# A change to a kernel

A Trainium2 kernel in raw Bass. Each change is traced through the code before it is run; then its result is given, and at the end why.

## The inputs

From the reference program:

~~~python
D_MODEL = 1024
BATCH = 1
SEQ = 256
DEPTH = 4
CHUNK = 64
QBLOCK = 128
ROPE_THETA = 10000.0
EPS = 1e-6
N_MIXERS = 3
N_A = (DEPTH + 2) // 3
N_B = (DEPTH + 1) // 3
N_C = DEPTH // 3
A_WIDTH = D_MODEL
CONV_WIDTH = 3
B_HEADS = 16
B_HEAD_DIM = 64
B_WIDTH = B_HEADS * B_HEAD_DIM
IDX_HEADS = 8
IDX_DIM = 64
IDX_ROPE_DIM = 32
TOPK_MAX = 256
B_IN_COLS = 4 * B_WIDTH + IDX_HEADS * IDX_DIM + IDX_DIM + IDX_HEADS
C_HEADS = 16
C_Q_LORA = 384
C_KV_LORA = 256
C_NOPE = 64
C_ROPE = 32
C_V = 64
C_QK = C_NOPE + C_ROPE
C_WIDTH = C_HEADS * C_V
C_IN_COLS = C_Q_LORA + C_KV_LORA + C_ROPE + C_WIDTH
DEPTH_2 = 2
N_MIXERS_2 = 2
EXPAND = 2
D_INNER = EXPAND * D_MODEL
POOL_WINDOWS = (2, 4, 8, 16)
N_POOL_GROUPS = len(POOL_WINDOWS)
POOL_GROUP_DIM = D_INNER // N_POOL_GROUPS
SB_HEADS = 16
SB_QK_DIM = 64
SB_V_DIM = D_INNER // SB_HEADS
SB_QK_WIDTH = SB_HEADS * SB_QK_DIM
Q_BLOCK = 128
RMS_EPS = 1e-6
N_POOL_LAYERS = (DEPTH_2 + 1) // 2
N_SB_LAYERS = DEPTH_2 // 2
def setup_inputs(seed=0):
    out = dict(first_inputs(seed))
    for name, value in second_inputs(seed + 1).items():
        if name != "x":
            out[name + "_2"] = value
    return out
def setup_inputs(seed=0):
    import zlib
    import numpy as np
    out = dict(_drawn_inputs(seed))
    spreads = {}
    factors = {'b_norm': 2.781,
     'b_q_norm': 8.0,
     'b_k_norm': 8.0,
     'c_norm': 8.0,
     'c_q_lat_norm': 8.0,
     'c_kv_lat_norm': 8.0,
     'c_q_norm': 8.0,
     'c_k_norm': 8.0,
     'norm_g_2': 4.042,
     'pool_scale_2': 7.192,
     'norm_f_2': 2.712}
    for name, (base, spread) in spreads.items():
        noise = np.random.default_rng([zlib.crc32(name.encode()), seed]).standard_normal(out[name].shape)
        drawn = base * np.exp(spread * noise) if base else spread * noise
        out[name] = __import__('jax').numpy.asarray(drawn.astype(out[name].dtype))
    for name, factor in factors.items():
        out[name] = (out[name] * factor).astype(out[name].dtype)
    return out
~~~

## The kernel

This version passes the check below. Parts that the changes do not touch are left out, as marked.

~~~python
from contextlib import ExitStack
import numpy as np
import concourse.bass as bass
from concourse import mybir
F32 = mybir.dt.float32
F32R = mybir.dt.float32r
I32 = mybir.dt.int32
ACT = mybir.ActivationFunctionType
ALU = mybir.AluOpType
ds = bass.ds
P = 128
D = 1024
T = 256
NK = D // P
NT = T // P
SLOT = 4096
EPS = 1e-6
NEG = -1.0e30
HIDDEN = -1.0e38
TAKEN = -3.0e38
TOPK = 64
HEADS = 16
W384 = 384
MAGIC = 12582912.0
TWO_PI = (6.28125, 0.0019350051879882812, float(np.float32(2 * np.pi - 6.28125 - 0.0019350051879882812)))
PI_SAFE = 3.1415925
A0, B0, C0, A1, P0, S0, END = 0, 10, 22, 36, 46, 62, 78
G_A, G_CW, G_CB, G_B, G_C, G_N2, G_NF = 0, 16, 64, 80, 88, 96, 112
G_QL, G_KVL, G_BQ, G_BK, G_CQ, G_CK, G_PS = 120, 123, 125, 126, 127, 128, 129
G_CK1 = 145
G_COLS = 146
C_ID, C_ONE, C_TRI, C_RB, C_RI, C_SEL1, C_SEL2, C_INV = 0, 128, 256, 384, 512, 640, 671, 701
C_COLS = 703
# ... lines 34 to 38 left out
    for col, block, half, used in ((C_RB, 64, 32, 64), (C_RI, 64, 16, 32)):
# ... lines 40 to 57 left out
    head_sel = np.repeat(np.eye(HEADS), 64, 1).astype(np.float32)
    return c, chunk, stick, count.reshape(1, 4 * T), head_sel
class Chain:
    def __init__(self, eng, sem):
        self.eng, self.sem, self.n, self.reg, self.per = eng, sem, 0, None, 0
    def value(self):
        return self.n if self.reg is None else self.reg * self.per + self.n
    def link(self, ins):
        self.n += 1
        ins.then_inc(self.sem, 1)
        self.eng.wait_ge(self.sem, self.value())
    def enter(self, reg, first, per):
        self.reg, self.per, self.n, self.start = reg, per, self.n - first * per, self.n
    def leave(self, trips):
        used = self.n + 0
        self.reg, self.n = None, self.start + trips * self.per
        return used
def build(nc, a, out):
    ctx = ExitStack()
    with ctx:
        base = [16512]
        def at(name, shape, dt, offset):
            return nc.alloc_sbuf_tensor_at(name, shape, dt, offset=offset)
        def put(name, shape, dt=F32):
            n = int(np.prod(shape[1:])) * 4
            offset = base[0]
            base[0] = (offset + n + 31) // 32 * 32
            return at(name, shape, dt, offset)
# ... lines 86 to 90 left out
        xh, xl = put("xh", [P, NK, T], F32R), put("xl", [P, NK, T], F32R)
        yh_at = base[0]
        yh, yl = put("yh", [P, NK, T], F32R), put("yl", [P, NK, T], F32R)
        sqx = at("sqx", [P, NK, T], F32, xh_at)
        sqy = at("sqy", [P, NK, T], F32, yh_at)
        arena_at = base[0]
        arena = put("arena", [P, 48, T])
        tile_bytes = 4 * T
        y2h = at("y2h", [P, NK, T], F32R, arena_at)
        y2l = at("y2l", [P, NK, T], F32R, arena_at + 8 * tile_bytes)
        pad = [at(f"pad{i}", [P, 4, T + 16], F32, arena_at + (16 + 5 * i) * tile_bytes) for i in range(3)]
        ph = at("ph", [P, 4, T], F32R, arena_at + 31 * tile_bytes)
        pl = at("pl", [P, 4, T], F32R, arena_at + 35 * tile_bytes)
        upad = at("upad", [P, T + 2], F32, arena_at + 18 * tile_bytes)
        xrow = at("xrow", [P, NT, D], F32, arena_at)
        grow = at("grow", [P, 2, P], F32, arena_at + 22 * tile_bytes)
        vB = at("vB", [P, NT, 1024], F32, arena_at + 16 * tile_bytes)
        vC = at("vC", [P, NT, 1024], F32, arena_at + 32 * tile_bytes)
        vS = at("vS", [P, NT, 2048], F32, arena_at + 16 * tile_bytes)
        score = at("score", [P, W384], F32, arena_at + 37 * tile_bytes)
        relu = [at(f"relu{i}", [P, W384], F32, arena_at + 37 * tile_bytes + 4 * W384 * (i + 1)) for i in range(2)]
        head_sel = at("head_sel", [HEADS, 64 * HEADS], F32, arena_at + 42 * tile_bytes)
        yrow = at("yrow", [P, NT, D], F32, arena_at + 16 * tile_bytes)
        count = at("count", [P, 4 * T], F32, arena_at + 43 * tile_bytes)
        cst = put("cst", [P, C_COLS])
        ident, ones, tri = (cst[:, c:c + P] for c in (C_ID, C_ONE, C_TRI))
        rotB, rotI = cst[:, C_RB:C_RB + P], cst[:, C_RI:C_RI + P]
        G = put("G", [P, G_COLS])
        table = put("table", [P, 4, T])
        mask = put("mask", [P, W384])
# ... lines 121 to 127 left out
        work = put("work", [P, 6, W384])
        ytmp = put("ytmp", [P, T])
        ropeA = work[:, 0:2, 0:T]
        assert base[0] <= 229344, base[0]
        acc = ctx.enter_context(nc.psum_tensor("acc", [P, 4, 512], F32))
        aux = ctx.enter_context(nc.psum_tensor("aux", [P, 4, 512], F32))
        sems = {}
        def sem(name):
            if name not in sems:
                sems[name] = ctx.enter_context(nc.semaphore(name))
            return sems[name]
# ... lines 139 to 142 left out
        def acc_tile(s, n):
            return acc[:, 2 * s + n // 2, (n % 2) * T:(n % 2) * T + T]
        def logit_buf(h):
            return work[:, (0, 1, 4)[h % 3], :], stat[:, h % 3, :]
        def aux_tile(n):
            return aux[:, n // 2, (n % 2) * T:(n % 2) * T + T]
# ... lines 149 to 156 left out
            shapes[first] = shapes[first + 1] = (4, 1024)
        for first in (P0 + 12, S0 + 12):
            for u in range(first, first + 4):
                shapes[u] = (4, 1024)
        def unit_shape(u):
            return shapes.get(u, (8, 512))
        def half_cut(u):
            k, c = unit_shape(u)
            return (k + 1) // 2 * c, k * c
        FILL = [(0, 0, 8), (1, 0, 8)] + [(f, 4 * half, 4) for f in range(2, 6) for half in range(2)]
        FILLED = (1, 2, 4, 6, 8, 10)
        def free_slot(eng, u):
            eng.wait_ge(lo_ready, 2 * u - 2)
        @block.sync
        def _(sp):
            def load(u, pieces):
                if u >= 2:
                    free_slot(sp, u)
                for dst, src in pieces:
                    sp.dma_start(dst, src).then_inc(landed[u % 2], 16)
            def slot(u, k, c):
                return raw[u % 2][:, 0:k * c].rearrange("p (k c) -> p k c", k=k)
            def rows(w, k0, k, c0, c):
                return w.rearrange("(k p) c -> p k c", p=P)[:, k0:k0 + k, c0:c0 + c]
            def plain(u, w, k0, c0):
                k, c = unit_shape(u)
                if k % 4 == 0:
                    cuts = [(i * k // 4, k // 4, 0, c) for i in range(4)]
                else:
                    cuts = [(0, k, i * c // 4, c // 4) for i in range(4)]
                load(u, [(slot(u, k, c)[:, ka:ka + kn, ca:ca + cn], rows(w, k0 + ka, kn, c0 + ca, cn))
                         for ka, kn, ca, cn in cuts])
            def conv_layer(u0, j):
                src = a["a_w_in"][j].rearrange("(k p) (s c) -> s p k c", p=P, s=4)
                def step(b, f, guard):
                    dst = slot(b, 8, 512)
                    if guard is not None:
                        sp.wait_ge(lo_ready, guard)
                    for s in range(4):
                        sp.dma_start(dst[:, :, s * P:s * P + P], src[s][:, :, ds(f * P, P)])\
                            .then_inc(landed[b], 16)
                if u0 == 0:
                    for b in range(2):
                        step(b, b, None)
                else:
                    for b in range(2):
                        step(b, b, 2 * (u0 + b) - 2)
                with sp.Fori(1, 4) as i:
                    for b in range(2):
                        step(b, i * 2 + b, i * 4 + 2 * (u0 + b) - 2)
                for h in range(2):
                    plain(u0 + 8 + h, a["a_w_out"][j], 4 * h, 0)
            sp.dma_start(cst[:, :], a["constants"]).then_inc(sem("cst_in"), 16)
            for t in range(NT):
                sp.dma_start(xrow[:, t, :], a["x"][0, t * P:(t + 1) * P, :]).then_inc(sem("x_in"), 16)
# ... lines 212 to 242 left out
                plain(S0 + 12 + h, a["sb_w_out_2"][0], 4 * h, 0)
            for t in range(NT):
                sp.wait_ge(sem("row_ready"), 2 * t + 2)
                sp.dma_start(out[0, t * P:(t + 1) * P, :], yrow[:, t, :]).then_inc(sem("stored"), 16)
            sp.wait_ge(sem("stored"), 16 * NT)
        @block.scalar
        def _(act):
            me = Chain(act, sem("act_chain"))
            A = nc.scalar.activation
            act.dma_start(table[:, 3, :].bitcast(I32), a["positions"].broadcast_to([P, T]))\
                .then_inc(sem("pos_in"), 16)
            act.dma_start(mask[:, :], a["chunk_mask"]).then_inc(sem("mask_in"), 16)
            act.dma_start(head_sel[:, :], a["head_sel"]).then_inc(sem("sel_in"), 16)
            act.wait_ge(sem("grow_clear"), 1)
            n = 0
            for col, name, c in ((G_A, "a_norm", 16), (G_CW, "a_conv_w", 48), (G_CB, "a_conv_b", 16),
                                 (G_B, "b_norm", 8), (G_C, "c_norm", 8), (G_N2, "norm_g_2", 16),
                                 (G_NF, "norm_f_2", 8), (G_QL, "c_q_lat_norm", 3), (G_KVL, "c_kv_lat_norm", 2)):
                act.dma_start(grow[col:col + c, 0, :], a[name].rearrange("(n c) -> n c", c=P))\
                    .then_inc(sem("grow_in"), 16)
            for half in range(2):
                act.dma_start(grow[G_BQ:G_BQ + 1, 0, 64 * half:64 * half + 64], a["b_q_norm"])\
                    .then_inc(sem("grow_in"), 16)
                act.dma_start(grow[G_BK:G_BK + 1, 0, 64 * half:64 * half + 64], a["b_k_norm"])\
                    .then_inc(sem("grow_in"), 16)
            act.dma_start(grow[G_CQ:G_CQ + 1, 0, 0:96], a["c_q_norm"]).then_inc(sem("grow_in"), 16)
            act.dma_start(grow[0:1, 1, 0:96], a["c_k_norm"]).then_inc(sem("grow_in"), 16)
            act.dma_start(grow[17:18, 1, 0:64], a["c_k_norm"][:, 0:64]).then_inc(sem("grow_in"), 16)
            act.dma_start(grow[1:17, 1, :], a["pool_scale_2"].rearrange("(n c) -> n c", c=P))\
                .then_inc(sem("grow_in"), 16)
            def split_half(b, lo, hi):
                A(whi[b][:, lo:hi], raw[b][:, lo:hi], ACT.Copy).then_inc(hi_ready, 1)
            def split(u, part=(0, 1)):
                cut, end = half_cut(u)
                if 0 in part:
                    act.wait_ge(landed[u % 2], 64 * (u // 2 + 1))
                    if u >= 2:
                        act.wait_ge(unit_done, u - 1)
                    split_half(u % 2, 0, cut)
                if 1 in part:
                    split_half(u % 2, cut, end)
            def renorm(m, gain):
                if gain is not None:
                    for n in range(NK):
                        act.wait_ge(sem("x_ready"), 4 * m + n // 2 + 1)
                        A(xh[:, n, :], xT[:, n, :], ACT.Copy, scale=G[:, gain + n:gain + n + 1])\
                            .then_inc(sem("xh_ready"), 1)
                for n in range(2):
                    act.wait_ge(sem("x_ready"), 4 * m + 2 * n + 2)
                    A(arena[:, 4 * n:4 * n + 4, :], xT[:, 4 * n:4 * n + 4, :], ACT.Square)\
                        .then_inc(sem("sq_ready"), 1)
            def root(m):
                act.wait_ge(sem("ms_ready"), m + 1)
                A(rT[:, 2:4], rT[:, 0:2], ACT.Sqrt).then_inc(sem("sd_ready"), 1)
            def y_high(count, dst, src):
                act.wait_ge(sem("y_ready"), count)
                A(dst, src, ACT.Copy).then_inc(sem("yh_ready"), 1)
            y_count = [0]
            def conv_layer(u0, m):
                cgS, zr, sz, yA = (arena[:, n, :] for n in (10, 12, 14, 17))
                def step(b, i, j, u):
                    act.wait_ge(unit_done, u + 1)
                    A(cgS, acc_tile(b, 1), ACT.Copy).then_inc(sem("cg_ready"), 1)
                    act.wait_ge(landed[b], i * 64 + 64 * (u0 // 2 + 2))
                    split_half(b, 0, SLOT // 2)
                    act.wait_ge(sem("zr_ready"), ky + j + 1)
                    A(sz, zr, ACT.Silu).then_inc(sem("sz_ready"), 1)
                    split_half(b, SLOT // 2, SLOT)
                    act.wait_ge(sem("y_ready"), y0 + j + 1)
                    A(yh[:, ds(j, 1), :], yA, ACT.Copy).then_inc(sem("yh_ready"), 1)
                y0 = y_count[0]
                ky = 0 if m == 0 else 8
                for b in range(2):
                    step(b, 0, b, u0 + b)
                with act.Fori(1, 4) as i:
                    for b in range(2):
                        step(b, i, i * 2 + b, i * 2 + (u0 + b))
                y_count[0] += 8
                split(u0 + 10)
# ... lines 322 to 327 left out
                act.wait_ge(sem("angle_ready"), n + 1)
# ... lines 329 to 334 left out
            def squares(dst, src, count):
                act.wait_ge(sem("qk_raw"), count)
                A(dst, src, ACT.Square).then_inc(sem("qk_sq"), 1)
            def head_root(count, buf):
                act.wait_ge(sem("hms_ready"), count)
                A(buf, buf, ACT.Sqrt).then_inc(sem("hsd_ready"), 1)
# ... lines 341 to 355 left out
            def values(v, u, n, s):
                act.wait_ge(unit_done, u + 1)
                for t in range(NT):
                    A(v[:, t, 512 * n:512 * n + 512], acc[:, 2 * s + t, :], ACT.Copy,
                      scale=rT[:, 4 + t:5 + t]).then_inc(sem("v_ready"), 1)
# ... lines 361 to 365 left out
            def silu(t, n, count):
                act.wait_ge(sem("z_raw"), count)
                A(arena[:, t:t + n, :], arena[:, t:t + n, :], ACT.Silu).then_inc(sem("z_ready"), 1)
# ... lines 369 to 474 left out
            for i in range(HEADS + 3):
# ... lines 476 to 490 left out
                    A(work[:, 4 + h % 2, :], work[:, h % 2, :], ACT.Exp).then_inc(sem("a_ready"), 1)
                if i in FILLED:
                    if f % 2:
                        silu(32 + 4 * (f // 2 + 1), 4, 9 + f // 2 + 1)
                        nc.scalar.preload_act_table_set("natural_log_exp_and_others")
                    split(S0 + 8 + f)
                if i >= 3:
                    h = i - 3
                    y_count[0] += 1
                    y_high(y_count[0], (yh if h < 8 else xh)[:, h % 8, :], ytmp[:, :])
            split(S0 + 14)
            split(S0 + 15)
            renorm(6, None)
            root(6)
            act.wait_ge(sem("rt_ready"), 7)
            for t in range(NT):
                for c in range(2):
                    act.wait_ge(sem("out_psum"), 2 * t + c + 1)
                    A(yrow[:, t, 512 * c:512 * c + 512], acc[:, 2 * t + c, :], ACT.Copy,
                      scale=rT[:, 4 + t:5 + t]).then_inc(sem("row_ready"), 1)
        @block.vector
        def _(dve):
            me = Chain(dve, sem("dve_chain"))
            V = nc.vector
            TT, TS, STT = V.tensor_tensor, V.tensor_scalar, V.scalar_tensor_tensor
            def split_half(b, lo, hi):
                TT(wlo[b][:, lo:hi], raw[b][:, lo:hi], whi[b][:, lo:hi].bitcast(F32), ALU.subtract)\
                    .then_inc(lo_ready, 1)
            def split(u):
                cut, end = half_cut(u)
                dve.wait_ge(hi_ready, 2 * u + 1)
                split_half(u % 2, 0, cut)
                dve.wait_ge(hi_ready, 2 * u + 2)
                split_half(u % 2, cut, end)
            def renorm(m, gain):
                if m == 0:
                    dve.wait_ge(sem("x_psum"), 1)
                for c in range(4):
                    if m:
                        if c < 3:
                            dve.wait_ge(sem("out_bank"), 3 * (m - 1) + c + 1)
                        else:
                            dve.wait_ge(unit_done, (A0, B0, C0, A1, P0, S0, END)[m])
                    dst = xT[:, 2 * c:2 * c + 2, :]
                    src = aux[:, c, :].rearrange("p (n t) -> p n t", n=2)
                    if m == 0:
                        V.tensor_copy(dst, src).then_inc(sem("x_ready"), 1)
                    else:
                        TT(dst, src, dst, ALU.add).then_inc(sem("x_ready"), 1)
                    if gain is None:
                        continue
                    for n in (2 * c, 2 * c + 1):
                        dve.wait_ge(sem("x_ready"), 4 * m + c + 1)
                        dve.wait_ge(sem("xh_ready"), 8 * m + n + 1)
                        STT(xl[:, n, :], xT[:, n, :], G[:, gain + n:gain + n + 1], xh[:, n, :].bitcast(F32),
                            ALU.mult, ALU.subtract).then_inc(sem("xl_ready"), 1)
            def newton(x, ms, t):
                me.link(TT(t, x, x, ALU.mult))
                me.link(STT(t, t, -0.5, ms, ALU.mult, ALU.mult))
                return STT(x, t, 1.5, x, ALU.add, ALU.mult)
            def factor(m, square=False, spread=True):
                dve.wait_ge(sem("ssq_done"), m + 1)
                TS(rT[:, 0:2], aux[:, 0, 0:2], 1.0 / D, EPS, ALU.mult, ALU.add).then_inc(sem("ms_ready"), 1)
                dve.wait_ge(sem("ms_ready"), m + 1)
                dve.wait_ge(sem("sd_ready"), m + 1)
                me.link(V.reciprocal(rT[:, 4:6], rT[:, 2:4]))
                newton(rT[:, 4:6], rT[:, 0:2], rT[:, 6:8]).then_inc(sem("rt_ready"), 1)
                if not spread:
                    return
                dve.wait_ge(sem("r_psum"), m + 1)
                me.link(V.tensor_copy(r[:, :], aux[:, 1, 0:T]))
                if square:
                    TT(r2[:, :], r[:, :], r[:, :], ALU.mult).then_inc(sem("r2_ready"), 1)
            def two(ap):
                return ap.rearrange("p (n t) -> p n t", n=2)
            rb = r[:, :].rearrange("p (n t) -> p n t", n=1).broadcast_to([P, 2, T])
            def take(u, t, name, scale=None, s=None):
                dve.wait_ge(unit_done, u + 1)
                for c in range(2):
                    src, dst = two(acc[:, 2 * (u % 2 if s is None else s) + c, :]), arena[:, t + 2 * c:t + 2 * c + 2, :]
                    if scale is None:
                        ins = TT(dst, src, rb, ALU.mult)
                    else:
                        ins = STT(dst, src, scale, rb, ALU.mult, ALU.mult)
                ins.then_inc(sem(name), 1)
            dve.wait_ge(sem("g_psum"), 1)
            me.link(V.tensor_copy(G[:, :], acc[:, 0, 0:G_COLS]))
            renorm(0, G_A)
            split(0)
            split(1)
            factor(0, square=True)
            def conv_layer(u0, j2, k):
                cgS, u0t, zr, bgr, sz, c1, g, yA = (arena[:, n, :] for n in (10, 11, 12, 13, 14, 15, 16, 17))
                w0 = G_CW + 24 * j2
                def col(n, j):
                    return G[:, ds(j + n, 1)]
                def step(b, j, u):
                    dve.wait_ge(unit_done, u + 1)
                    TT(zr, acc_tile(b, 3), r[:, :], ALU.mult).then_inc(sem("zr_ready"), 1)
                    dve.wait_ge(sem("cg_ready"), j + (8 * k + 1))
                    TT(u0t, cgS, acc_tile(b, 2), ALU.mult).then_inc(sem("u0_ready"), 1)
                    TT(bgr, acc_tile(b, 0), r[:, :], ALU.mult).then_inc(sem("acc_free"), 1)
                    dve.wait_ge(hi_ready, u * 2 + 5)
                    split_half(b, 0, SLOT // 2)
                    dve.wait_ge(sem("u_ready"), j + (8 * k + 1))
                    me.link(TS(c1, upad[:, 2:T + 2], col(w0 + 16, j), col(G_CB + 8 * j2, j), ALU.mult, ALU.add))
                    me.link(STT(c1, upad[:, 1:T + 1], col(w0 + 8, j), c1, ALU.mult, ALU.add))
                    me.link(STT(c1, upad[:, 0:T], col(w0, j), c1, ALU.mult, ALU.add))
                    dve.wait_ge(hi_ready, u * 2 + 6)
                    split_half(b, SLOT // 2, SLOT)
                    dve.wait_ge(sem("gate_ready"), j + (8 * k + 1))
                    TT(yA, c1, g, ALU.mult).then_inc(sem("y_ready"), 1)
                for b in range(2):
                    step(b, b, u0 + b)
                with dve.Fori(1, 4) as i:
                    me.enter(i, 1, 6)
                    for b in range(2):
                        step(b, i * 2 + b, i * 2 + (u0 + b))
                me.leave(3)
            conv_layer(A0, 0, 0)
            split(A0 + 10)
            dve.wait_ge(sem("pos_in"), 16)
            me.link(V.tensor_copy(arena[:, 0, :], table[:, 3, :].bitcast(I32)))
            for n in range(2):
                ang = arena[:, 1, :]
                me.link(TS(ang, arena[:, 0, :], cst[:, C_INV + n:C_INV + n + 1], None, ALU.mult))
                for s, quarter in ((0, 0.25), (1, 0.0)):
                    k_, w_ = arena[:, 2, :], work[:, 2 * n + s, 0:T]
                    me.link(TS(k_, ang, float(1 / (2 * np.pi)), quarter, ALU.mult, ALU.add))
                    me.link(TS(k_, k_, MAGIC, None, ALU.add))
                    me.link(TS(k_, k_, MAGIC, None, ALU.subtract))
                    me.link(STT(w_, k_, -TWO_PI[0], ang, ALU.mult, ALU.add))
                    me.link(STT(w_, k_, -TWO_PI[1], w_, ALU.mult, ALU.add))
                    me.link(STT(w_, k_, -TWO_PI[2], w_, ALU.mult, ALU.add))
                    if quarter:
                        me.link(TS(w_, w_, float(np.pi / 2), None, ALU.add))
                    TS(w_, w_, -PI_SAFE, PI_SAFE, ALU.max, ALU.min).then_inc(sem("angle_ready"), 1)
            renorm(1, G_B)
            split(B0 + 1)
            factor(1)
            take(B0, 32, "idx_raw")
            split(B0 + 2)
            u = B0 + 1
            dve.wait_ge(unit_done, u + 1)
            TT(arena[:, 36, :], acc_tile(1, 0), r[:, :], ALU.mult).then_inc(sem("idx_raw"), 1)
            for t in range(NT):
# ... lines 637 to 640 left out
            def rope_sin(rows, sin, b):
                n = rope_n[0]
                dve.wait_ge(sem("rot_psum"), n + 1)
                if n >= 2:
                    dve.wait_ge(sem("rope_done"), n - 1)
                TT(work[rows, 2 + n % 2, 0:T], aux[rows, 3, 0:T], sin[rows], ALU.mult)\
                    .then_inc(sem("sin_ready"), 1)
                rope_n[0] += 1
            ALL = slice(0, P)
# ... lines 650 to 671 left out
            def head_mean(count, buf, src, width):
                dve.wait_ge(sem("ssq_heads"), count)
                TS(buf, src, 1.0 / width, EPS, ALU.mult, ALU.add).then_inc(sem("hms_ready"), 1)
            def head_factor(n, sd, ms, t, src, width):
                dve.wait_ge(sem("hsd_ready"), n)
                me.link(V.reciprocal(sd, sd))
                me.link(TS(ms, src, 1.0 / width, EPS, ALU.mult, ALU.add))
                newton(sd, ms, t).then_inc(sem("hr_ready"), 1)
            head_mean(1, work[0:16, 4, 0:T], aux[0:16, 0, 0:T], 64)
            take(B0 + 4, 8, "qk_raw")
            split(B0 + 6)
            head_factor(1, work[0:16, 4, 0:T], r2[0:16, :], ytmp[0:16, :], aux[0:16, 0, 0:T], 64)
            def top64(lo, hi):
                s = score[:, lo:hi]
                me.link(STT(s, mask[:, lo:hi], HIDDEN / NEG, s, ALU.mult, ALU.add))
                for _ in range(TOPK // 8):
                    me.link(V.max(top8[:, :], s))
                    me.link(V.match_replace(s, top8[:, :], s, TAKEN))
                TS(pick[:, lo:hi], s, (HIDDEN + TAKEN) / 2, NEG, ALU.is_gt, ALU.mult).then_inc(sem("picked"), 1)
            top64(0, P)
            take(B0 + 5, 12, "qk_raw")
            split(B0 + 7)
            top64(P, W384)
            def norm_tile(n, tile, rows, gain):
                dve.wait_ge(sem("bc_psum"), n + 1)
                STT(tile, tile, G[rows, gain:gain + 1], aux[rows, 2, 0:T], ALU.mult, ALU.mult)\
                    .then_inc(sem("normed"), 1)
            def rope_group(tiles, rows, gain, sin, bc0, rot_rows):
                for i, tile in enumerate(tiles):
                    norm_tile(bc0 + i, tile, rows, gain)
                    if i:
                        rope_sin(rot_rows, sin, 0)
                rope_sin(rot_rows, sin, 0)
# ... lines 705 to 717 left out
            def gate(t, z0, bank, n):
                dve.wait_ge(sem("pv_done"), n)
                if gate_n[0]:
                    dve.wait_ge(sem("yl_ready"), gate_n[0])
                TT(ytmp[:, :], acc[:, bank, 0:T], arena[:, z0 + t, :], ALU.mult).then_inc(sem("y_ready"), 1)
                gate_n[0] += 1
            gate_n = [8]
# ... lines 725 to 785 left out
            def copy_heads(u, rows, t):
                dve.wait_ge(unit_done, u + 1)
                for c in range(2):
                    ins = V.tensor_copy(arena[rows, t + 2 * c:t + 2 * c + 2, :], two(acc[:, 2 * (u % 2) + c, :])[rows])
                ins.then_inc(sem("qk_raw"), 1)
# ... lines 791 to 833 left out
                    dve.wait_ge(sem("yl_ready"), 32 + g)
# ... lines 835 to 878 left out
            for i in range(HEADS + 3):
                if i < HEADS:
                    dve.wait_ge(sem("z_psum"), i + 1)
                    if i >= 2:
                        dve.wait_ge(sem("a_ready"), i - 1)
                    TT(work[:, i % 2, :], aux[:, i % 2, 0:W384], mask[:, :], ALU.add).then_inc(sem("zs_ready"), 1)
                if i in FILLED:
                    f = FILLED.index(i)
                    if f % 2:
                        take(S0 + 6 + f, 32 + 4 * (f // 2 + 1), "z_raw", s=1)
                if 1 <= i <= HEADS:
                    h = i - 1
                    dve.wait_ge(sem("ln_ready"), h + 1)
                    l = work[:, 2 + h % 2, :]
                    STT(l, work[:, h % 2, :], 0.0, l, ALU.max, ALU.add).then_inc(sem("sp_ready"), 1)
                    dve.wait_ge(sem("c_psum"), h + 1)
                    TT(work[:, h % 2, :], work[:, h % 2, :], aux[:, 2 + h % 2, 0:W384], ALU.subtract)\
# ... lines 896 to 898 left out
                if i >= 3:
                    h = i - 3
                    dve.wait_ge(sem("sb_pv"), h + 1)
                    dve.wait_ge(sem("z_ready"), 9 + h // 4)
                    dve.wait_ge(sem("yl_ready"), gate_n[0])
                    TT(ytmp[:, :], acc[:, h % 2, 0:T], arena[:, 32 + h, :], ALU.mult).then_inc(sem("y_ready"), 1)
                    gate_n[0] += 1
            split(S0 + 14)
            split(S0 + 15)
            renorm(6, None)
            for n in range(NK):
                dve.wait_ge(sem("x_ready"), 24 + n // 2 + 1)
                TS(arena[:, 8 + n, :], xT[:, n, :], G[:, G_NF + n:G_NF + n + 1], None, ALU.mult)\
                    .then_inc(sem("xg_ready"), 1)
            factor(6, spread=False)
        @block.gpsimd
        def _(pool):
            TT = nc.gpsimd.tensor_tensor
            me = Chain(pool, sem("pool_chain"))
            nc.gpsimd.memset(grow[:, :, :], 1.0).then_inc(sem("grow_clear"), 1)
            yl_n = [0]
            def y_low(dst, src, high):
                yl_n[0] += 1
                pool.wait_ge(sem("yh_ready"), yl_n[0])
                TT(dst, src, high.bitcast(F32), ALU.subtract).then_inc(sem("yl_ready"), 1)
            def conv_layer(k):
                cgS, u0t, zr, bgr, sz, c1, g, yA = (arena[:, n, :] for n in (10, 11, 12, 13, 14, 15, 16, 17))
                if k == 1:
                    pool.wait_ge(sem("x_ready"), 13)
                    pool.dma_start(count[:, :], a["counts"].broadcast_to([P, 4 * T])).then_inc(sem("count_in"), 16)
                me.link(nc.gpsimd.memset(upad[:, 0:2], 0.0))
                pool.wait_ge(sem("r2_ready"), k + 1)
                y0 = yl_n[0]
                with pool.Fori(0, 8) as j:
                    pool.wait_ge(sem("u0_ready"), j + (8 * k + 1))
                    TT(upad[:, 2:T + 2], u0t, r2[:, :], ALU.mult).then_inc(sem("u_ready"), 1)
                    pool.wait_ge(sem("acc_free"), j + (8 * k + 1))
                    pool.wait_ge(sem("sz_ready"), j + (8 * k + 1))
                    TT(g, bgr, sz, ALU.mult).then_inc(sem("gate_ready"), 1)
                    pool.wait_ge(sem("yh_ready"), j + (y0 + 1))
                    TT(yl[:, ds(j, 1), :], yA, yh[:, ds(j, 1), :].bitcast(F32), ALU.subtract)\
                        .then_inc(sem("yl_ready"), 1)
                yl_n[0] += 8
            conv_layer(0)
            rope_n = [0]
            def rope(tile, cos, rows, raw_sem, count):
                n = rope_n[0]
                pool.wait_ge(sem(raw_sem), count)
                if n >= 2:
                    pool.wait_ge(sem("rope_done"), n - 1)
                me.link(TT(ropeA[rows, n % 2, :], tile, cos[rows], ALU.mult))
                pool.wait_ge(sem("sin_ready"), n + 1)
                TT(tile, ropeA[rows, n % 2, :], work[rows, 2 + n % 2, 0:T], ALU.add).then_inc(sem("rope_done"), 1)
                rope_n[0] += 1
            ALL, K4, Q4 = slice(0, P), slice(64, 96), slice(0, 96)
            pool.wait_ge(sem("table_ready"), 4)
            for n in range(5):
                rope(arena[:, 32 + n, :], table[:, 2, :], ALL, "idx_raw", 1 if n < 4 else 2)
            for t in range(16):
                rope(arena[:, t, :], table[:, 0, :], ALL, "normed", t + 1)
            def attention_low():
                for t in range(NK):
                    y_low(yl[:, t, :], ytmp[:, :], yh[:, t, :])
            attention_low()
            rope(arena[K4, 39, :], table[:, 2, :], K4, "krg", 1)
            pool.wait_ge(sem("rope_done"), 22)
            nc.gpsimd.tensor_copy(arena[K4, 16:32, :], arena[K4, 39:40, :].broadcast_to([32, 16, T]))\
                .then_inc(sem("kr_spread"), 1)
# ... lines 967 to 969 left out
            conv_layer(1)
            pool.wait_ge(sem("x_ready"), 17)
            for i in range(3):
                ins = nc.gpsimd.memset(pad[i][:, :, 0:16], 0.0)
            ins.then_inc(sem("pad_clear"), 1)
            mid = slice(16, 16 + T)
            for g in range(4):
                pool.wait_ge(sem("ph_ready"), g + 1)
                TT(pl[:, :, :], pad[2][:, :, mid], ph[:, :, :].bitcast(F32), ALU.subtract).then_inc(sem("pl_ready"), 1)
                rows = slice(4 * (g % 2), 4 * (g % 2) + 4)
                hi, lo = (yh, yl) if g < 2 else (y2h, y2l)
                y_low(lo[:, rows, :], pad[1][:, :, mid], hi[:, rows, :])
            pool.dma_start(mask[:, :], a["stick_mask"]).then_inc(sem("stick_in"), 16)
            for h in range(HEADS):
                hi, lo = (yh, yl) if h < 8 else (xh, xl)
                y_low(lo[:, h % 8, :], ytmp[:, :], hi[:, h % 8, :])
            pool.wait_ge(sem("stick_in"), 16)
        @block.tensor
        def _(pe):
            def mm(out_, lhsT, rhs, start, stop=False):
                return nc.tensor.matmul(out_, lhsT, rhs, start=start, stop=stop, skip_group_check=True)
            def three(out_, wh, wl, h, l, start):
                mm(out_, wh, h, start)
                mm(out_, wh, l, False)
                return mm(out_, wl, h, False)
            def w_view(u, k, c):
                return (whi[u % 2][:, 0:k * c].rearrange("p (k c) -> p k c", k=k),
                        wlo[u % 2][:, 0:k * c].rearrange("p (k c) -> p k c", k=k))
            def unit(u, tiles, h, l, before=None, k0=0, first=True, part=None):
                K, C = unit_shape(u)
# ... lines 1000 to 1013 left out
            def in_tiles(s):
                return [(acc_tile(s, n), P * n, P) for n in range(4)]
            def x_wait(m, extra=None):
                def before(k):
                    pe.wait_ge(sem("xl_ready"), 8 * m + k + 1)
                    if k == 6:
                        square_sums(m)
                return before
            def square_sums(m):
                pe.wait_ge(sem("sq_ready"), 2 * m + 2)
                pe.wait_ge(sem("x_ready"), 4 * m + 4)
                for t in range(NT):
                    for n in range(NK):
                        ins = mm(aux[:, 0, t:t + 1], arena[:, n, t * P:t * P + P], ones[:, 0:1],
                                 n == 0 and t == 0)
                ins.then_inc(sem("ssq_done"), 1)
            def spread(m):
                pe.wait_ge(sem("rt_ready"), m + 1)
                for t in range(NT):
                    ins = mm(aux[:, 1, t * P:t * P + P], rT[:, 4 + t:5 + t].broadcast_to([P, P]), ident, True)
                ins.then_inc(sem("r_psum"), 1)
            def out_unit(u, k0, h, l, wait, first):
                unit(u, [(aux_tile(n), P * n, P) for n in range(NK)], h, l, wait, k0=k0, first=first)
            def last_out_unit(u, k0, h, l, before):
                wh, wl = w_view(u, 4, 1024)
                pe.wait_ge(lo_ready, 2 * u + 2)
                before()
                for n in range(NK):
                    c = slice(P * n, P * n + P)
                    for k in range(4):
                        ins = three(aux_tile(n), wh[:, k, c], wl[:, k, c], h[:, k0 + k, :], l[:, k0 + k, :], False)
                    if n % 2 and n < NK - 1:
                        ins.then_inc(sem("out_bank"), 1)
                ins.then_inc(unit_done, 1)
            pe.wait_ge(sem("cst_in"), 16)
            pe.wait_ge(sem("grow_in"), 16 * 17)
            nc.tensor.transpose(acc[:, 0, 0:P], grow[:, 0, :], ident)
            nc.tensor.transpose(acc[:, 0, P:P + 18], grow[0:18, 1, :], ident[0:18, 0:18]).then_inc(sem("g_psum"), 1)
            pe.wait_ge(sem("x_in"), 32)
            for n in range(NK):
                for t in range(NT):
                    ins = nc.tensor.transpose(aux_tile(n)[:, t * P:t * P + P], xrow[:, t, n * P:n * P + P], ident)
            ins.then_inc(sem("x_psum"), 1)
            def out_pair(u, y0):
                out_unit(u, 0, yh, yl, lambda kt: pe.wait_ge(sem("yl_ready"), y0 + kt + 1), True)
                last_out_unit(u + 1, 4, yh, yl, lambda: pe.wait_ge(sem("yl_ready"), y0 + 8))
            def conv_layer(u0, m, k, y0):
                for b in range(2):
                    unit(u0 + b, in_tiles(b), xh, xl, x_wait(m) if b == 0 else None)
                    if b == 0:
                        spread(m)
                whv, wlv = zip(*(w_view(b, 8, 512) for b in range(2)))
                with pe.Fori(1, 4) as i:
                    for b in range(2):
                        pe.wait_ge(sem("acc_free"), i * 2 + (8 * k + b - 1))
                        for kt in range(8):
                            if kt in (0, 4):
                                pe.wait_ge(lo_ready, i * 4 + (2 * (u0 + b) + 1 + kt // 4))
                            for n in range(4):
                                ins = three(acc_tile(b, n), whv[b][:, kt, P * n:P * n + P],
                                            wlv[b][:, kt, P * n:P * n + P], xh[:, kt, :], xl[:, kt, :],
                                            kt == 0 and n % 2 == 0)
                        ins.then_inc(unit_done, 1)
                out_pair(u0 + 8, y0)
            conv_layer(A0, 0, 0, 0)
            unit(B0, in_tiles(0), xh, xl, x_wait(1))
            spread(1)
            u = B0 + 1
# ... lines 1082 to 1092 left out
            def rotate(tile, rot, rows, out_rows, wait, count):
                n = rot_n[0]
                pe.wait_ge(sem(wait), count)
                if n:
                    pe.wait_ge(sem("sin_ready"), n)
                mm(aux[0:out_rows, 3, 0:T], rot[rows, 0:out_rows], tile, True).then_inc(sem("rot_psum"), 1)
                rot_n[0] += 1
            ALL, K4, Q4 = slice(0, P), slice(64, 96), slice(0, 96)
            def taken(name, count):
                pe.wait_ge(sem(name), count)
# ... lines 1103 to 1118 left out
            def head_sums(dst, tiles, count, sel, lo, start, step, last=True):
                pe.wait_ge(sem("qk_sq"), count)
                for i, (tile, rows) in enumerate(tiles):
                    s = cst[rows, sel + lo - step * i:sel + lo - step * i + 16]
                    ins = mm(dst, s, tile, start and i == 0)
                return ins
# ... lines 1125 to 1129 left out
            def v_unit(u, s, k0=0, kn=8):
                wh, wl = w_view(u, 8, 512)
                for k in range(k0, k0 + kn):
                    if k in (0, 4):
                        pe.wait_ge(lo_ready, 2 * u + 1 + k // 4)
                    for t in range(NT):
                        tok = slice(t * P, t * P + P)
                        ins = three(acc[:, 2 * s + t, :], xh[:, k, tok], xl[:, k, tok], wh[:, k, :],
                                    wl[:, k, :], k == 0)
                if k0 + kn == 8:
                    ins.then_inc(unit_done, 1)
# ... lines 1141 to 1145 left out
            def spread_heads(factors, h, heads, m):
                n = bc_n[0]
                if n:
                    pe.wait_ge(sem("normed"), n)
                sel = ident[0:16, h:h + 1].broadcast_to([16, m]) if heads == 1 else head_sel[:, 64 * h:64 * h + P]
                mm(aux[0:m, 2, 0:T], sel, factors, True).then_inc(sem("bc_psum"), 1)
                bc_n[0] += 1
            def rope_group(tiles, factors, heads, rot, rows, m, first):
                for i, (h, tile) in enumerate(tiles):
                    spread_heads(factors, h, heads, m)
                    if i:
                        rotate(tiles[i - 1][1], rot, rows, m, "normed", first + i)
                rotate(tiles[-1][1], rot, rows, m, "normed", first + len(tiles))
            pe.wait_ge(sem("sel_in"), 16)
            def b_group(t0, buf):
                rope_group([(2 * (t % 8), arena[:, t, :]) for t in range(t0, t0 + 4)], work[0:16, buf, 0:T], 2,
                           rotB, ALL, P, t0)
# ... lines 1163 to 1200 left out
            def pair(t0):
                return lambda h: arena[64 * (h % 2):64 * (h % 2) + 64, t0 + h // 2, :]
# ... lines 1203 to 1220 left out
            def lat_wait(k0):
                return lambda k: pe.wait_ge(sem("latl_ready"), k0 + k + 1)
# ... lines 1223 to 1229 left out
            def sums_c(n):
                ins = head_sums(aux[0:16, 0, 0:T], [(sqx[Q4, 4 * (n % 2) + i, :], Q4) for i in range(4)],
                                4 + n + 1, C_SEL1, 15 - 4 * n, n == 0, 1)
                ins.then_inc(sem("ssq_heads"), 1)
            def k_sums_c(n):
                K64 = slice(0, 64)
                if n == 0:
                    pe.wait_ge(sem("kr_sq"), 1)
                    mm(aux[0:16, 0, T:2 * T], ones[K4, 0:16], work[K4, 5, 0:T], True).then_inc(sem("ssq_heads"), 1)
                ins = head_sums(aux[0:16, 0, T:2 * T], [(sqx[K64, 4 * (n % 2) + i, :], K64) for i in range(4)],
                                8 + n + 1, C_SEL1, 15 - 4 * n, False, 1)
                ins.then_inc(sem("ssq_heads"), 1)
# ... lines 1242 to 1304 left out
            for h in range(3):
                src = (yh, yl) if h < 2 else (y2h, y2l)
                out_unit(P0 + 12 + h, 4 * (h % 2), *src,
                         lambda kt, h=h: pe.wait_ge(sem("yl_ready"), 32 + h + 1), h == 0)
            last_out_unit(P0 + 15, 4, y2h, y2l, lambda: pe.wait_ge(sem("yl_ready"), 36))
            unit(S0, in_tiles(0), xh, xl, x_wait(5))
            spread(5)
            unit(S0 + 1, in_tiles(1), xh, xl)
# ... lines 1313 to 1349 left out
                    h = i - 2
                    pe.wait_ge(sem("a_ready"), h + 1)
                    pe.wait_ge(sem("v_ready"), 8 + 2 * (h // 4 + 1))
                    if h >= 2:
                        pe.wait_ge(sem("y_ready"), 36 + h - 1)
                    o, w = acc[:, h % 2, :], work[:, 4 + h % 2, :]
                    mm(o[:, 0:T], vS[:, 0, P * h:P * h + P], w[:, 0:T], True)
                    mm(o[:, P:T], vS[:, 1, P * h:P * h + P], w[:, T:W384], False).then_inc(sem("sb_pv"), 1)
            for h in range(3):
                src = (yh, yl) if h < 2 else (xh, xl)
                out_unit(S0 + 12 + h, 4 * (h % 2), *src,
                         lambda kt, h=h: pe.wait_ge(sem("yl_ready"), 36 + 4 * h + kt + 1), h == 0)
            last_out_unit(S0 + 15, 4, xh, xl, lambda: pe.wait_ge(sem("yl_ready"), 52))
            square_sums(6)
            pe.wait_ge(sem("y_ready"), 52)
            for t in range(NT):
                for c in range(2):
                    for n in range(4 * c, 4 * c + 4):
                        pe.wait_ge(sem("xg_ready"), n + 1)
                        ins = nc.tensor.transpose(acc[:, 2 * t + c, (n % 4) * P:(n % 4) * P + P],
                                                  arena[:, 8 + n, t * P:t * P + P], ident)
                    ins.then_inc(sem("out_psum"), 1)
_INS = ["x", "positions", "a_norm", "a_w_in", "a_conv_w", "a_conv_b", "a_w_out", "b_norm", "b_w_in", "b_q_norm",
# ... lines 1373 to 1375 left out
_FLAT = ["a_norm", "a_conv_w", "a_conv_b", "b_norm", "c_norm", "c_q_lat_norm", "c_kv_lat_norm", "norm_g_2",
         "pool_scale_2", "norm_f_2"]
def kernel(**inputs):
# ... lines 1379 to 1386 left out
    a = {name: nc.dram_tensor("in_" + name, v.shape, mybir.dt.from_np(v.dtype), kind="ExternalInput").ap()
         for name, v in arrays.items()}
    out = nc.dram_tensor("out", (1, T, D), F32, kind="ExternalOutput").ap()
# ... lines 1390 to 1393 left out
~~~

## The check

Each version is built for the chip and then run in the instruction-level simulator with its race detector on. The run must end, and the outputs must be finite and agree with the reference within bounds. A version can fail by a data race, a semaphore race, a deadlock, NaN or inf, wrong values, a read of memory that it has not written, or a refusal by the build. The simulator fills memory that was never written with NaN and refuses most reads of bytes that still belong to an earlier tile.

## Change 1, to the kernel above

~~~diff
--- before.py
+++ after.py
@@ -98,6 +98,8 @@
         tile_bytes = 4 * T
         y2h = at("y2h", [P, NK, T], F32R, arena_at)
         y2l = at("y2l", [P, NK, T], F32R, arena_at + 8 * tile_bytes)
+        ySh = at("ySh", [P, NK, T], F32R, arena_at + 32 * tile_bytes)
+        ySl = [at(f"ySl{i}", [P, 4, T], F32R, arena_at + 8 * i * tile_bytes) for i in range(2)]
         pad = [at(f"pad{i}", [P, 4, T + 16], F32, arena_at + (16 + 5 * i) * tile_bytes) for i in range(3)]
         ph = at("ph", [P, 4, T], F32R, arena_at + 31 * tile_bytes)
         pl = at("pl", [P, 4, T], F32R, arena_at + 35 * tile_bytes)
@@ -163,8 +165,8 @@
         def half_cut(u):
             k, c = unit_shape(u)
             return (k + 1) // 2 * c, k * c
-        FILL = [(0, 0, 8), (1, 0, 8)] + [(f, 4 * half, 4) for f in range(2, 6) for half in range(2)]
-        FILLED = (1, 2, 4, 6, 8, 10)
+        FILL = [(f, 4 * half, 4) for f in range(6) for half in range(2)]
+        FILLED = (2, 4, 6, 8, 10, 12)
         def free_slot(eng, u):
             eng.wait_ge(lo_ready, 2 * u - 2)
         @block.sync
@@ -249,10 +251,6 @@
         def _(act):
             me = Chain(act, sem("act_chain"))
             A = nc.scalar.activation
-            act.dma_start(table[:, 3, :].bitcast(I32), a["positions"].broadcast_to([P, T]))\
-                .then_inc(sem("pos_in"), 16)
-            act.dma_start(mask[:, :], a["chunk_mask"]).then_inc(sem("mask_in"), 16)
-            act.dma_start(head_sel[:, :], a["head_sel"]).then_inc(sem("sel_in"), 16)
             act.wait_ge(sem("grow_clear"), 1)
             n = 0
             for col, name, c in ((G_A, "a_norm", 16), (G_CW, "a_conv_w", 48), (G_CB, "a_conv_b", 16),
@@ -497,7 +495,7 @@
                 if i >= 3:
                     h = i - 3
                     y_count[0] += 1
-                    y_high(y_count[0], (yh if h < 8 else xh)[:, h % 8, :], ytmp[:, :])
+                    y_high(y_count[0], (yh if h < 8 else ySh)[:, h % 8, :], ytmp[:, :])
             split(S0 + 14)
             split(S0 + 15)
             renorm(6, None)
@@ -573,10 +571,10 @@
                     else:
                         ins = STT(dst, src, scale, rb, ALU.mult, ALU.mult)
                 ins.then_inc(sem(name), 1)
+            split(0)
             dve.wait_ge(sem("g_psum"), 1)
             me.link(V.tensor_copy(G[:, :], acc[:, 0, 0:G_COLS]))
             renorm(0, G_A)
-            split(0)
             split(1)
             factor(0, square=True)
             def conv_layer(u0, j2, k):
@@ -609,22 +607,6 @@
                 me.leave(3)
             conv_layer(A0, 0, 0)
             split(A0 + 10)
-            dve.wait_ge(sem("pos_in"), 16)
-            me.link(V.tensor_copy(arena[:, 0, :], table[:, 3, :].bitcast(I32)))
-            for n in range(2):
-                ang = arena[:, 1, :]
-                me.link(TS(ang, arena[:, 0, :], cst[:, C_INV + n:C_INV + n + 1], None, ALU.mult))
-                for s, quarter in ((0, 0.25), (1, 0.0)):
-                    k_, w_ = arena[:, 2, :], work[:, 2 * n + s, 0:T]
-                    me.link(TS(k_, ang, float(1 / (2 * np.pi)), quarter, ALU.mult, ALU.add))
-                    me.link(TS(k_, k_, MAGIC, None, ALU.add))
-                    me.link(TS(k_, k_, MAGIC, None, ALU.subtract))
-                    me.link(STT(w_, k_, -TWO_PI[0], ang, ALU.mult, ALU.add))
-                    me.link(STT(w_, k_, -TWO_PI[1], w_, ALU.mult, ALU.add))
-                    me.link(STT(w_, k_, -TWO_PI[2], w_, ALU.mult, ALU.add))
-                    if quarter:
-                        me.link(TS(w_, w_, float(np.pi / 2), None, ALU.add))
-                    TS(w_, w_, -PI_SAFE, PI_SAFE, ALU.max, ALU.min).then_inc(sem("angle_ready"), 1)
             renorm(1, G_B)
             split(B0 + 1)
             factor(1)
@@ -913,9 +895,13 @@
             factor(6, spread=False)
         @block.gpsimd
         def _(pool):
-            TT = nc.gpsimd.tensor_tensor
+            TT, TS = nc.gpsimd.tensor_tensor, nc.gpsimd.tensor_scalar
             me = Chain(pool, sem("pool_chain"))
             nc.gpsimd.memset(grow[:, :, :], 1.0).then_inc(sem("grow_clear"), 1)
+            pool.dma_start(table[:, 3, :].bitcast(I32), a["positions"].broadcast_to([P, T]))\
+                .then_inc(sem("pos_in"), 16)
+            pool.dma_start(mask[:, :], a["chunk_mask"]).then_inc(sem("mask_in"), 16)
+            pool.dma_start(head_sel[:, :], a["head_sel"]).then_inc(sem("sel_in"), 16)
             yl_n = [0]
             def y_low(dst, src, high):
                 yl_n[0] += 1
@@ -939,6 +925,24 @@
                     TT(yl[:, ds(j, 1), :], yA, yh[:, ds(j, 1), :].bitcast(F32), ALU.subtract)\
                         .then_inc(sem("yl_ready"), 1)
                 yl_n[0] += 8
+            pool.wait_ge(sem("pos_in"), 16)
+            me.link(nc.gpsimd.tensor_copy(arena[:, 24, :], table[:, 3, :].bitcast(I32)))
+            for n in range(2):
+                ang = arena[:, 25, :]
+                me.link(TS(ang, arena[:, 24, :], cst[:, C_INV + n:C_INV + n + 1], None, ALU.mult))
+                for s, quarter in ((0, 0.25), (1, 0.0)):
+                    k_, w_ = arena[:, 26, :], work[:, 2 * n + s, 0:T]
+                    me.link(TS(k_, ang, float(1 / (2 * np.pi)), quarter, ALU.mult, ALU.add))
+                    me.link(TS(k_, k_, MAGIC, None, ALU.add))
+                    me.link(TS(k_, k_, MAGIC, None, ALU.subtract))
+                    src, part_ = ang, arena[:, 27, :]
+                    for part in TWO_PI:
+                        me.link(TS(part_, k_, -part, None, ALU.mult))
+                        me.link(TT(w_, src, part_, ALU.add))
+                        src = w_
+                    if quarter:
+                        me.link(TS(w_, w_, float(np.pi / 2), None, ALU.add))
+                    TS(w_, w_, -PI_SAFE, PI_SAFE, ALU.max, ALU.min).then_inc(sem("angle_ready"), 1)
             conv_layer(0)
             rope_n = [0]
             def rope(tile, cos, rows, raw_sem, count):
@@ -981,8 +985,8 @@
                 y_low(lo[:, rows, :], pad[1][:, :, mid], hi[:, rows, :])
             pool.dma_start(mask[:, :], a["stick_mask"]).then_inc(sem("stick_in"), 16)
             for h in range(HEADS):
-                hi, lo = (yh, yl) if h < 8 else (xh, xl)
-                y_low(lo[:, h % 8, :], ytmp[:, :], hi[:, h % 8, :])
+                hi, lo = (yh[:, h], yl[:, h]) if h < 8 else (ySh[:, h - 8], ySl[h // 4 - 2][:, h % 4])
+                y_low(lo, ytmp[:, :], hi)
             pool.wait_ge(sem("stick_in"), 16)
         @block.tensor
         def _(pe):
@@ -1046,14 +1050,14 @@
                         ins.then_inc(sem("out_bank"), 1)
                 ins.then_inc(unit_done, 1)
             pe.wait_ge(sem("cst_in"), 16)
-            pe.wait_ge(sem("grow_in"), 16 * 17)
-            nc.tensor.transpose(acc[:, 0, 0:P], grow[:, 0, :], ident)
-            nc.tensor.transpose(acc[:, 0, P:P + 18], grow[0:18, 1, :], ident[0:18, 0:18]).then_inc(sem("g_psum"), 1)
             pe.wait_ge(sem("x_in"), 32)
             for n in range(NK):
                 for t in range(NT):
                     ins = nc.tensor.transpose(aux_tile(n)[:, t * P:t * P + P], xrow[:, t, n * P:n * P + P], ident)
             ins.then_inc(sem("x_psum"), 1)
+            pe.wait_ge(sem("grow_in"), 16 * 17)
+            nc.tensor.transpose(acc[:, 0, 0:P], grow[:, 0, :], ident)
+            nc.tensor.transpose(acc[:, 0, P:P + 18], grow[0:18, 1, :], ident[0:18, 0:18]).then_inc(sem("g_psum"), 1)
             def out_pair(u, y0):
                 out_unit(u, 0, yh, yl, lambda kt: pe.wait_ge(sem("yl_ready"), y0 + kt + 1), True)
                 last_out_unit(u + 1, 4, yh, yl, lambda: pe.wait_ge(sem("yl_ready"), y0 + 8))
@@ -1356,10 +1360,10 @@
                     mm(o[:, 0:T], vS[:, 0, P * h:P * h + P], w[:, 0:T], True)
                     mm(o[:, P:T], vS[:, 1, P * h:P * h + P], w[:, T:W384], False).then_inc(sem("sb_pv"), 1)
             for h in range(3):
-                src = (yh, yl) if h < 2 else (xh, xl)
-                out_unit(S0 + 12 + h, 4 * (h % 2), *src,
+                hi, lo = (yh[:, 4 * h:4 * h + 4], yl[:, 4 * h:4 * h + 4]) if h < 2 else (ySh[:, 0:4], ySl[0])
+                out_unit(S0 + 12 + h, 0, hi, lo,
                          lambda kt, h=h: pe.wait_ge(sem("yl_ready"), 36 + 4 * h + kt + 1), h == 0)
-            last_out_unit(S0 + 15, 4, xh, xl, lambda: pe.wait_ge(sem("yl_ready"), 52))
+            last_out_unit(S0 + 15, 0, ySh[:, 4:8], ySl[1], lambda: pe.wait_ge(sem("yl_ready"), 52))
             square_sums(6)
             pe.wait_ge(sem("y_ready"), 52)
             for t in range(NT):
~~~

### Trace

**Step 1, the hunks.**
- Buffers: `ySh` covers arena tiles 32–39, `ySl[0]` tiles 0–3, `ySl[1]` tiles 8–11. They alias the arena and add no space.
- `FILL`/`FILLED`: every fill unit is now cut in halves (12 entries), consumed at i = 2, 4, 6, 8, 10, 12.
- Scalar: three DMAs (`pos_in`, `mask_in`, `sel_in`) leave its queue; heads 8–15 now write `ySh`.
- Vector: `split(0)` moves before the `g_psum` wait; the angle block is removed.
- Pool: gains `TS`, the three DMAs, and the angle block before `conv_layer(0)` (arena 24–27, `work` 0–3, `cst`, `table` 3); `y_low` destinations change.
- Tensor: the x transposes now precede the gain transposes; the last output units read `yh`, `ySh` and `ySl` slices with `k0` = 0.

**Step 2, tiles of ySh.** Does `ySh` overwrite z values still needed? Head h writes tile 32 + h - 8. Head 8 writes tile 32, which is head 0's z. Its reader is `TT(ytmp[:, :], acc[:, h % 2, 0:T], arena[:, 32 + h, :], ALU.mult)` for h = 0. `y_high` first waits for `y_ready` of head 8, which Vector increments eight gates later. Head 12 writes 36, head 4's z. Head 15 writes 39, head 7's z. The late takes go to 40–43 (f = 3) and 44–47 (f = 5), outside 32–39. The `y_ready` wait in `y_high` closes this.

**Step 3, tiles of ySl.** Tiles 0–3 are first written for head 8, tiles 8–11 for head 12. The allocation of q and k among tiles 0–15 sits partly in omitted lines; with two heads per tile in `pair`, either group of four tiles covers heads 0–7. Head 8's `yh_ready` follows its `sb_pv`, so the logits of heads 0–7 are already through.

At the end, `renorm(6)` on Scalar squares into tiles 0–3 after `x_ready` 26. That follows `out_bank` 17, raised inside unit S0+15 after its n = 3, so S0+14, the reader of `ySl[0]`, is complete. Tiles 4–7 wait for `x_ready` 28.

Vector writes `arena[:, 8 + n, :]`; its n = 0 wait is only `x_ready` 25, while S0+15 may still read `ySl[1]` in tile 8. However, Vector has already gone through c = 3 of `renorm(6)`, with `dve.wait_ge(unit_done, ... END)` = 78. S0+15 is therefore finished before the first of those writes issues.

**Step 4, output units.** S0+12 reads `yh[:, 0:4]`, S0+13 `yh[:, 4:8]`, S0+14 `ySh[:, 0:4]` with `ySl[0]`, S0+15 `ySh[:, 4:8]` with `ySl[1]`. The waits for h = 2 are 36 + 8 + kt + 1 = 45..48, the low parts of heads 8–11; the last waits 52. Pool writes head 8 to `ySl[8//4-2]` = `ySl[0][:, 0]`, head 11 to `ySl[0][:, 3]`, head 12 to `ySl[1][:, 0]`, head 15 to `ySl[1][:, 3]`. Names and indices agree. The body of `unit` is partly omitted.

**Step 5, fill order.** With two halves per f, f = 0 ends at PE trip 1, f = 1 at trip 3, f = 5 at trip 11; the consumers stand at 2, 4 and 12. Head 4's product at PE trip 6 needs values from f = 0 (trip 2); head 8's at trip 10 needs f = 2 (trip 6); head 12's at 14 needs f = 4 (trip 10). Gates for heads 4, 8 and 12 at i = 7, 11 and 15 need z from i = 4, 8 and 12. All demands come later than their supplies. Fill banks are acc 2–3 (`s=1`) against `acc[:, h % 2]`; these are different banks. The PE lines that run `FILL` are omitted.

**Step 6, Vector's split(0).** It waits for `hi_ready` 1 and 2. Could Scalar be waiting on Vector first? Scalar's opening `split(0)` and `renorm(0, ...)` calls are in omitted lines, so their order cannot be settled. If `split(0)` comes first there, no cycle exists. No finding.

**Step 7, the PE prologue.** The x transposes write aux after `cst_in` and `x_in`; the gain transposes write acc bank 0. Vector waits for `g_psum`, copies `G` with a link, then waits for `x_psum`. Scalar reads `G` after `x_ready`, which comes after that linked copy. Ordered.

**Step 8, removed waits.** Vector loses `pos_in` and a run of links. The old Vector block also sat behind `dve.wait_ge(sem("g_psum"), 1)`, and PE raises that only after `pe.wait_ge(sem("cst_in"), 16)`. The old read of the inverse frequencies thus had the constants' arrival behind it, indirectly. This ordering must be re-established on Pool.

**Step 9, Pool's new block.** Everything Pool does before it is printed:
- `memset(grow...)` incrementing `grow_clear`;
- three `dma_start` calls, with no waits;
- definitions only;
- `pool.wait_ge(sem("pos_in"), 16)`;
- `tensor_copy(arena[:, 24, :], table[:, 3, :].bitcast(I32))`, linked;
- `TS(ang, arena[:, 24, :], cst[:, C_INV + n:C_INV + n + 1], None, ALU.mult)`.

The last line reads `cst` column 701 for n = 0 and 702 for n = 1. Its writer is `sp.dma_start(cst[:, :], a["constants"]).then_inc(sem("cst_in"), 16)` on the sync queue. Does any Pool wait imply `cst_in`? `pos_in` counts only the positions DMA, issued by Pool itself. `pool_chain` counts only Pool's own work. The Trainium skill's DMA page states that nothing orders DMAs across engines and that only the full completion count tells the data has landed, and here the queues differ as well. The first Pool wait that reaches PE's work is `r2_ready` in `conv_layer(0)`, after the angle block. The read is therefore unordered with the DMA write on every schedule.

**Step 10, the rest of the block.** Arena 24–27 are clear of `xrow` (0–7), `grow` (22), conv tiles (10–17), `upad` (18–19) and `head_sel` (42–45). A [P,1] scalar operand and SBUF tensors raise no PSUM issue for Pool. The reduction is the same arithmetic with the multiply and add separated: k·(-part), then a sum. Intermediate results are linked; the unlinked final clamp writes a `w_` slot that later trips do not touch. `angle_ready` reaches 4 as before. `table[:, 3]` is read by the linked copy before any angle is released.

**Step 11, weighing.** The stick-layer aliasing holds by the waits quoted. The certain fault is Pool's read of `cst[:, 701]` against the constants load, with no `cst_in` wait anywhere upstream. The missing order itself exists on every schedule and at the very start of the run. The order of Scalar's first calls remains unseen and ranks below. The forecast is that the race detector reports this pair first.

Verdict before the run: it fails with a data race (chance of passing: 4 in 100).

### Result

The version failed with a data race.

~~~text
RaceCondition: Single-core race (core 0)
READ(cst_85) without proper synchronization with prior op WRITE(cst_85) that updates cst_in to 16, but this READ only waited on cst_in >= 0. The prior op is SDMA packets on HWDGE queue of SP (qSPDynamicHW) engines 0,1,2,3,4,5,6,7,8,9,10,11,12,13,14,15 (#0 on engine 0).
Prior Instruction I-101 :  SP DMACopy out=[dt.float32@cst_85_set:[[703, 128], [1, 703]]] in=[dt.float32@in_constants_set:[[703, 128], [1, 703]]] queue=qSPDynamicHW mode=Copy oob_is_err=True cce_op=AluOpType.bypass single_packet=False ant_dge_precooked=True  update:S[cst_in]+=16
Current Instruction I-3662 :  PL TensorScalarPtr wait:S[pool_chain]>=1 out=[dt.float32@arena_62_set+6400:[[12288, 128], [1, 256]]] in=[dt.float32@arena_62_set+6144:[[12288, 128], [1, 256]], dt.float32@cst_85_set+701:[[703, 128], [1, 1]]] op0=AluOpType.mult reverse0=False op1=AluOpType.bypass reverse1=False apply_transpose=False is_tensor_scalar_addr=False is_scalar_tensor_tensor=False is_tensor_tensor_scan=False negate_second_output=False  update:S[pool_chain]++1
~~~

## Trying a fix

Step 9 found this fault. READ(cst_85) at offset 701 is I-3662, Pool's first `TS` into `ang`, holding only `pool_chain` >= 1. The write is I-101 on SP's queue, which raises `cst_in` to 16. A repair can make Pool wait for that count before either column, 701 or 702, is read.

~~~diff
--- before.py
+++ after.py
@@ -927,4 +927,5 @@
                 yl_n[0] += 8
             pool.wait_ge(sem("pos_in"), 16)
+            pool.wait_ge(sem("cst_in"), 16)
             me.link(nc.gpsimd.tensor_copy(arena[:, 24, :], table[:, 3, :].bitcast(I32)))
             for n in range(2):
~~~

The constants load is the only DMA shown to raise `cst_in`, so 16 means that all of it has landed before Pool's loop reads either column. SP issues that load with no wait, so the new wait can close no cycle. What remains is what the first race may have hidden: the order of Scalar's first calls, the left-out lines that run `FILL`, and the stick layer's aliases. Their printed waits hold, which makes a pass likely. Chance of passing: 86 in 100.

The patched version failed with a data race.

~~~text
RaceCondition: Single-core race (core 0)
READ(mask_88) without proper synchronization with prior op WRITE(mask_88) that updates mask_in to 16, but this READ only waited on mask_in >= 0. The prior op is SDMA packets on SWDGE queue 0 (qPoolDynamic) engines 0,1,2,3,4,5,6,7,8,9,10,11,12,13,14,15 (#1 on engine 0).
Prior Instruction I-3657 :  PL DMACopy out=[dt.float32@mask_88_set:[[384, 128], [1, 384]]] in=[dt.float32@in_chunk_mask_set:[[384, 128], [1, 384]]] queue=qPoolDynamic mode=Copy oob_is_err=True cce_op=AluOpType.bypass single_packet=False ant_dge_precooked=False  update:S[mask_in]+=16
[cut]
~~~

### A second try, on top of the first

The first fault is gone, and another that it hid now shows. I-3657 is Pool's chunk-mask load, which raises `mask_in` to 16; a read of `mask` has `mask_in` >= 0 behind it. The message is cut before the reader; the likeliest is Vector's first `top64`. No printed line waits for `mask_in`. Before, Scalar's queue issued this load ahead of the gain loads, and each DMA engine's count lands after its earlier writes. PE's wait for `grow_in` 16 * 17 thus covered the mask, and `g_psum` carried that to Vector. The move to Pool's queue removed this cover. `head_sel` has PE's `sel_in` wait and `positions` has Pool's `pos_in` wait. A wait on Pool before its angles and `conv_layer(0)` orders the load before later readers on any engine.

~~~diff
--- before.py
+++ after.py
@@ -928,4 +928,5 @@
             pool.wait_ge(sem("pos_in"), 16)
             pool.wait_ge(sem("cst_in"), 16)
+            pool.wait_ge(sem("mask_in"), 16)
             me.link(nc.gpsimd.tensor_copy(arena[:, 24, :], table[:, 3, :].bitcast(I32)))
             for n in range(2):
~~~

PE's output units of the first conv layer need `yl_ready`, which Pool raises only behind the new wait. Vector's `renorm(1, G_B)` needs those units, and Scalar needs `angle_ready`, so the later mask readers follow the load. Pool waits for a load that it issued itself, so no cycle arises. A left-out line could hide an earlier reader, and the left-out fill lines and the stick layer's aliases are still untested; neither looks likely to fail. Chance of passing: 87 in 100.

The patched version passed the check.

The pass confirms that Pool's two waits order the `cst` and `mask` loads; the patched version was not run on a chip. The patch cures both races but adds more order than needed: no printed Pool compute reads `mask`, yet Pool's angles and first conv layer now wait for it. A `mask_in` wait on Vector before `top64(0, P)` is another place, if no left-out line reads `mask` earlier; that reader was a guess.

## Why change 1 failed

Two rules decide the case, both from the Trainium skill's page on DMA bandwidth and descriptors. For `cst`: nothing orders DMAs across the engines, and only the full semaphore increment says that the data has landed. In the passing kernel the read stood on Vector, behind `dve.wait_ge(sem("g_psum"), 1)`, which PE raises only after its `cst_in` wait. The move lost that indirect order.

For `mask`: a DMA engine's semaphore increment lands after that engine's earlier writes, so a later load's full count covers a load issued before it on the same queue if the later one runs on every engine that the earlier one used. The 16-row gain loads on Scalar's queue use all 16, as the mask load does. A full count says nothing of a load issued after it. On Pool's queue the `positions` load comes before the mask load, so the `pos_in` wait does not cover the mask, and the gain loads no longer follow it on one queue.

A chip is exposed too: Pool could read stale inverse frequencies and build wrong rope tables. How often the load would lose is not run.

The trace in hindsight. Step 9 decided the first fault, and step 8 had already traced the lost protection through `g_psum`. Step 8 did not look for the readers of `mask` and `head_sel`, whose loads also moved to Pool. That left the second fault unseen: the mask load had been covered only by the gain loads behind it on Scalar's queue. `head_sel` has PE's own `sel_in` wait. The first result settles the unordered read of `cst`, the next one that of `mask`. Steps 3, 4, 5 and 6 touched left-out lines (tile layout, the body of `unit`, PE's use of `FILL`, Scalar's first calls). The patched version's pass speaks for them only in the simulator.

To carry over. When a block moves to another engine, list every operand it reads, constants included, and find on the new engine a wait that implies each writer's completion. The old engine may have had that order only indirectly, through a semaphore that another engine raised after its own wait. When a load moves to another queue, list its readers too: a later load's count on the old queue may have been all that covered it.
